# A change to a kernel

A Trainium2 kernel in Tile. Each change is traced through the code before it is run; then its result is given, and at the end why.

## The inputs

From the reference program:

~~~python
D_MODEL = 2048
BATCH = 1
SEQ = 512
DEPTH = 1
DA_HEADS = 4
DA_QK_DIM = 64
DA_V_DIM = 128
Q_BLOCK = 128
HG_HEADS = 6
HG_K_DIM = 128
HG_V_DIM = 128
HG_CHUNK = 16
NSA_HEADS = 6
NSA_KV_HEADS = 2
NSA_GROUP = NSA_HEADS // NSA_KV_HEADS
NSA_DIM = 128
CMP_LEN = 32
CMP_STRIDE = 16
CMP_HIDDEN = 256
SLC_BLOCK = 64
SLC_TOPK = 16
SLC_Q_BLOCK = 64
WINDOW = 512
WIN_Q_BLOCK = 128
FORCE_BONUS = 1.0e4
D_A = DA_HEADS * DA_V_DIM
D_B = HG_HEADS * HG_V_DIM
D_C = NSA_HEADS * NSA_DIM
D_MIX = D_A + D_B + D_C
D_FF = ((8 * D_MODEL // 3 + 255) // 256) * 256
IN_SIZES = (
    DA_HEADS * 2 * DA_QK_DIM, DA_HEADS * 2 * DA_QK_DIM, D_A,
    HG_HEADS * HG_K_DIM, HG_HEADS * HG_K_DIM, D_B, D_B,
    D_C,
    NSA_KV_HEADS * NSA_DIM, NSA_KV_HEADS * NSA_DIM,
    NSA_KV_HEADS * NSA_DIM, NSA_KV_HEADS * NSA_DIM,
    NSA_KV_HEADS * NSA_DIM, NSA_KV_HEADS * NSA_DIM,
    NSA_HEADS * 3,
)
D_IN = sum(IN_SIZES)
kernel_name = "hymba_diffattn_hgrn2_nsa_trunk"
~~~

The reference program's inputs, by name, type and shape:

~~~text
x: float32 [1, 512, 2048]
attn_norm: float32 [1, 2048]
w_in: float32 [1, 2048, 6930]
da_lam_q1: float32 [1, 64]
da_lam_k1: float32 [1, 64]
da_lam_q2: float32 [1, 64]
da_lam_k2: float32 [1, 64]
da_norm: float32 [1, 4, 128]
hg_gamma: float32 [1, 768]
hg_norm: float32 [1, 6, 128]
nsa_pe_k: float32 [1, 32, 128]
nsa_pe_v: float32 [1, 32, 128]
nsa_ck_w1: float32 [1, 4096, 256]
nsa_ck_w2: float32 [1, 256, 128]
nsa_cv_w1: float32 [1, 4096, 256]
nsa_cv_w2: float32 [1, 256, 128]
w_out: float32 [1, 2048, 2048]
ffn_norm: float32 [1, 2048]
w_gate: float32 [1, 2048, 5632]
w_up: float32 [1, 2048, 5632]
w_down: float32 [1, 5632, 2048]
final_norm: float32 [2048]
~~~

## The kernel

This version passes the check below. Parts that the changes do not touch are left out, as marked.

~~~python
from contextlib import ExitStack, nullcontext
import numpy as np
import concourse.bass as bass
import concourse.tile as tile
from concourse import mybir
from concourse._compat import with_exitstack
F32 = mybir.dt.float32
F32R = mybir.dt.float32r
BF16 = mybir.dt.bfloat16
I32 = mybir.dt.int32
AF = mybir.ActivationFunctionType
ALU = mybir.AluOpType
AX = mybir.AxisListType
PSUM = bass.MemoryType.PSUM
P = 128
T = 512
NT = T // P
DM = 2048
KT = DM // P
D_IN = 6930
D_FF = 5632
FT = D_FF // P
LEVELS = (64, 32, 16, 8, 4, 2, 1)
NL = len(LEVELS)
O_AQ, O_AK, O_AV = 0, 512, 1024
O_BF, O_BQ, O_BI, O_BG = 1536, 2304, 3072, 3840
O_CQ, O_KC, O_VC, O_KS, O_VS, O_KW, O_VW = 4608, 5376, 5632, 5888, 6144, 6400, 6656
NCMP = 31
LAM_INIT = 0.2
EPS = 1e-6
NSLOT = 12
STEP, A_STEP = 2560.0, 3840.0
N_D = 3 * 256 + 64
C_ID, C_U, C_D = 0, 128, 384
C_MASK = C_D + N_D
C_CMP = C_MASK + 128
C_PAD = C_CMP + 128
C_ALL = C_PAD + 8
# ... lines 39 to 44 left out
    after = (r > s).astype(np.float32)
# ... lines 46 to 64 left out
def level_masks():
    i = np.arange(P)[:, None]
    return np.concatenate(
        [((i // (2 * m) == np.arange(64 // m)[None, :]) & (i % (2 * m) < m)) for m in LEVELS], axis=1
    ).astype(np.int32)
@with_exitstack
def tile_hymba(ctx: ExitStack, tc: tile.TileContext, x, attn_norm, w_in, q1, k1, q2, k2, da_norm, hg_norm,
# ... lines 72 to 74 left out
    pe, act, dve, pool, sp = nc.tensor, nc.scalar, nc.vector, nc.gpsimd, nc.sync
    ctx.enter_context(tc.manual_schedule(engines={mybir.EngineType.PE}))
    const = ctx.enter_context(tc.tile_pool(name="const", bufs=1))
    big = ctx.enter_context(tc.tile_pool(name="big", bufs=4))
    slots = ctx.enter_context(tc.tile_pool(name="slots", bufs=NSLOT))
    raws = ctx.enter_context(tc.tile_pool(name="raws", bufs=6))
    rings = ctx.enter_context(tc.tile_pool(name="rings", bufs=4))
    pspj = ctx.enter_context(tc.tile_pool(name="pspj", bufs=4, space=PSUM))
    psat = ctx.enter_context(tc.tile_pool(name="psat", bufs=3, space=PSUM))
    psacc = ctx.enter_context(tc.tile_pool(name="psacc", bufs=1, space=PSUM))
    def slot(name):
        return slots.tile([P, 1024], F32, name=name, tag="slot")
    def pj(name):
        return pspj.tile([P, 512], F32, name=name, tag="pj")
    def at(name):
        return psat.tile([P, 512], F32, name=name, tag="at")
    def acc(name):
        return psacc.tile([P, 512], F32, name=name, tag="acc")
    def bank_set(odd, name):
        if odd:
            return [(at if j < 3 else acc)(f"{name}{j}") for j in range(4)]
        return [pj(f"{name}{j}") for j in range(4)]
    def mm(o, l, r, start, stop, **kw):
        return pe.matmul(o, l, r, start=start, stop=stop, **kw)
    def bcast_row(row, n):
        return bass.AP(tensor=row.tensor, offset=row.offset, ap=[[0, P], [1, n]])
    def col_load(dst, row, n):
        sp.dma_start(dst, bass.AP(tensor=row.tensor, offset=row.offset, ap=[[1, P], [P, n]]))
    uid = [0]
    hurry = [True]
    def rush():
        return tc.high_priority() if hurry[0] else nullcontext()
# ... lines 107 to 109 left out
    def step_lane(lane):
        while lane:
            try:
                next(lane[0])
                return True
            except StopIteration:
                lane.pop(0)
        return False
    def tick(ns):
        owed[0] += ns
        while owed[0] > step_ns[0] - 1:
            owed[0] -= step_ns[0]
            for lane in lanes:
                step_lane(lane)
    def drain(lane):
        while step_lane(lane):
            pass
    act.preload_act_table_set("natural_log_exp_and_others")
    ident = const.tile([P, P], F32, name="ident")
    sp.dma_start(ident, ctab[:, C_ID:C_ID + P])
    mhalf = const.tile([P, 4], F32, name="mhalf")
    pool.memset(mhalf, -0.5)
    def rstd_of(dst, ss, n, dim):
        pool.tensor_scalar(dst, ss, 1.0 / dim, EPS, op0=ALU.mult, op1=ALU.add)
        pool.tensor_tensor(dst, dst, mhalf[:, :n], op=ALU.pow)
    def split(hi, lo, src):
        act.activation(hi, src, AF.Copy)
        dve.tensor_tensor(lo, src, hi.bitcast(F32), op=ALU.subtract)
    def new_big(name):
        return [big.tile([P, 4, 2, T], F32R, name=f"{name}{i}", tag="big") for i in range(4)]
    def hi_of(tl, k):
        return tl[k // 4][:, k % 4, 0, :]
    def lo_of(tl, k):
        return tl[k // 4][:, k % 4, 1, :]
    def copy_out(i, dst, src, scale=None):
        if i % 2 == 0:
            act.activation(dst, src, AF.Copy, **({} if scale is None else {"scale": scale}))
        elif scale is None:
            dve.tensor_copy(dst, src)
        else:
            dve.tensor_scalar(dst, src, scale, None, op0=ALU.mult)
    def normed(tt, halves, ss, gain, spool, hns, before=None):
        rs = spool.tile([P, 1], F32, name=f"rs{uid[0]}{tt}", tag="rs", bufs=4)
        rstd_of(rs, ss, 1, DM)
        for hf in range(2):
            if before:
                before(hf)
            dve.scalar_tensor_tensor(hns[hf], halves[hf], rs, gain[:, hf * 1024:(hf + 1) * 1024],
                                     op0=ALU.mult, op1=ALU.mult)
    def to_d_major(tt, b, hns, dst):
        ps = at(f"hps{uid[0]}{tt}{b}")
        for j in range(4):
            o = (b % 2 * 4 + j) * P
            pe.transpose(ps[:, j * P:(j + 1) * P], hns[b // 2][:, o:o + P], ident)
        ts = slice(tt * P, (tt + 1) * P)
        psv = ps.rearrange("p (j t) -> p j t", j=4)
        act.activation(dst[b][:, :, 0, ts], psv, AF.Copy)
        dve.tensor_tensor(dst[b][:, :, 1, ts], psv, dst[b][:, :, 0, ts].bitcast(F32), op=ALU.subtract)
    def wstream(src, kts, col0, n, keep=None, parts=1, step=0):
# ... lines 169 to 171 left out
        for g in range(0, len(kts), per_dma):
            ks = kts[g:g + per_dma]
            uid[0] += 1
            with rush():
                raw = raws.tile([P, 1024], F32, name=f"raw{uid[0]}", tag="raw")
# ... lines 177 to 182 left out
            for a in range(0, len(ks), per):
                kk = ks[a:a + per]
                uid[0] += 1
                with rush():
                    if keep is None:
                        w = rings.tile([P, 2, 512], F32R, name=f"w{uid[0]}", tag="ring")
# ... lines 189 to 195 left out
        ps = banks or [pj(f"{name}{j}") for j in range(n // P)]
# ... lines 197 to 209 left out
    def mm3(ps, ah, al, wh, wl, first, last):
        mm(ps, ah, wh, first, False)
        mm(ps, ah, wl, False, False)
        mm(ps, al, wh, False, last)
    def proj_t(src, col0, n, act_t, evac, name, kts=range(KT), banks=None, of=None, **parts):
        kts = list(kts)
        of = of or (lambda a, k: (hi_of(a, k), lo_of(a, k)))
        ps = banks or [pj(f"{name}{j}") for j in range(NT)]
# ... lines 218 to 229 left out
    def t256_step(ps, act_t, tt, kt, wh, wl):
        c = slice(tt * P, (tt + 1) * P)
        o = ps[tt // 2][:, (tt % 2) * 256:(tt % 2 + 1) * 256]
        ah, al = hi_of(act_t, kt)[:, c], lo_of(act_t, kt)[:, c]
        mm(o, ah, wh, kt == 0 and tt % 2 == 0, False, skip_group_check=True)
        mm(o, ah, wl, False, False, skip_group_check=True)
        mm(o, al, wh, False, kt == KT - 1 and tt % 2 == 1, skip_group_check=True)
    def proj_t256(src, col0, act_t, evac, name):
        ps = [pj(f"{name}{j}") for j in range(2)]
        for kt, wh, wl in wstream(src, range(KT), col0, 256):
            for tt in range(NT):
                t256_step(ps, act_t, tt, kt, wh, wl)
            if kt != KT - 1:
                tick(1280)
        for j in range(2):
            with rush():
                evac(j, ps[j])
        tick(1280)
    w_in2 = w_in[0]
    yT = [None] * KT
    with ExitStack() as p1:
        cb = p1.enter_context(tc.tile_pool(name="cb", bufs=1))
        ysp = p1.enter_context(tc.tile_pool(name="ysp", bufs=12))
        wk = p1.enter_context(tc.tile_pool(name="wk", bufs=1))
        def t2(tag, name, dt=F32):
            return wk.tile([P, 512], dt, name=name, tag=tag, bufs=1)
        def softplus_neg_abs(src, n, name):
            t = wk.tile([P, 512], F32, name=name, tag="lst", bufs=2)[:, :n]
            act.activation(t, src, AF.Abs)
            act.activation(t, t, AF.Exp, scale=-1.0)
            act.activation(t, t, AF.Ln, bias=1.0)
            return t
        pair = lambda s, j: s[:, j * 512:(j + 1) * 512]
        tv = lambda s: s.rearrange("p (t n) -> p t n", n=256)
        def ev_pair(dst):
            return lambda j, ps: copy_out(j, pair(dst, j), ps)
        hT = new_big("hT")
        gain1 = wk.tile([P, DM], F32, name="gain1", tag="KQ", bufs=1)
        xh = [[slot(f"x{tt}{hf}") for hf in range(2)] for tt in range(NT)]
        w0raw = [raws.tile([P, 1024], F32, name=f"raw0{k}", tag="raw") for k in range(4)]
        squares = raws.tile([P, 1024], F32, name="squares", tag="raw")
        grow = [slot(f"gr{hf}")[:1] for hf in range(2)]
        ones = const.tile([1, P], F32, name="ones")
        pool.memset(ones, 1.0)
        def load_x(tt):
            for hf in range(2):
                sp.dma_start(xh[tt][hf], x[0, tt * P:(tt + 1) * P, hf * 1024:(hf + 1) * 1024])
        def load_w0(k):
            sp.dma_start(w0raw[k].rearrange("p (k n) -> p k n", n=256),
                         w_in2[4 * k * P:4 * (k + 1) * P, O_BF:O_BF + 256].rearrange("(k p) n -> p k n", p=P))
        for hf in range(2):
            sp.dma_start(grow[hf], attn_norm[0:1, hf * 1024:(hf + 1) * 1024])
        load_x(0)
        for k in range(4):
# ... lines 284 to 288 left out
        def split_w0(ks, eng):
            for k in ks:
                if k < 12:
                    w = ysp.tile([P, 2, 256], F32R, name=f"w0{k}", tag=f"y{"bc"[k // 6]}{k % 6}", bufs=1)
                else:
                    w = rings.tile([P, 2, 512], F32R, name=f"w0{k}", tag="ring")[:, :, :256]
                r = w0raw[k // 4][:, (k % 4) * 256:(k % 4 + 1) * 256]
                act.activation(w[:, 0], r, AF.Copy)
                eng.tensor_tensor(w[:, 1], r, w[:, 0].bitcast(F32), op=ALU.subtract)
                w0.append(w)
        def prepare_x(tt, gain=None):
            hn = [slot(f"hn{tt}{hf}") for hf in range(2)]
            s2 = wk.tile([P, 2], F32, name=f"s2{tt}", tag="s2", bufs=4)
            for hf in range(2):
                act.activation(squares, xh[tt][hf], AF.Square, accum_out=s2[:, hf:hf + 1])
            ss = wk.tile([P, 1], F32, name=f"ss{tt}", tag="ss", bufs=4)
            pool.tensor_tensor(ss, s2[:, 0:1], s2[:, 1:2], op=ALU.add)
            normed(tt, xh[tt], ss, gain1, wk, hn, gain)
            return hn
        others = {mybir.EngineType.Activation, mybir.EngineType.DVE, mybir.EngineType.Pool}
        with tc.manual_schedule(engines=others):
# ... lines 310 to 312 left out
            def take_gain(hf):
                for q in (2 * hf, 2 * hf + 1):
                    dve.tensor_copy(gain1[:, q * 512:(q + 1) * 512], g[q])
            hn = prepare_x(0, take_gain)
            split_w0(range(12), pool)
            ps0 = [pj(f"pf0{j}") for j in range(2)]
            for tt in range(NT):
# ... lines 320 to 326 left out
                    t256_step(ps0, hT, tt, k, w0[k][:, 0], w0[k][:, 1])
            tri_u = cb.tile([P, 2 * P], F32R, name="tri_u")
            dmat = cb.tile([P, N_D], F32R, name="dmat")
            causal = cb.tile([P, P], BF16, name="causal")
            cmpmask = cb.tile([P, NT, 32], F32, name="cmpmask")
            ident_b = cb.tile([P, P], BF16, name="ident_b")
            lmask = cb.tile([P, 127], I32, name="lmask")
            r = raws.tile([P, 1024], F32, name="draw", tag="raw")
            sp.dma_start(r[:, :N_D], ctab[:, C_D:C_D + N_D])
            dve.tensor_copy(dmat, r[:, :N_D])
            r = raws.tile([P, 1024], F32, name="uraw", tag="raw")
            sp.dma_start(r[:, :2 * P], ctab[:, C_U:C_U + 2 * P])
            sp.dma_start(r[:, 2 * P:3 * P], ctab[:, C_MASK:C_MASK + P])
            sp.dma_start(cmpmask, ctab[:, C_CMP:C_CMP + P].rearrange("p (t n) -> p t n", n=32))
            dve.tensor_copy(tri_u, r[:, :2 * P])
            dve.tensor_copy(causal, r[:, 2 * P:3 * P])
            dve.tensor_copy(ident_b, ident)
            sp.dma_start(lmask, mtab[:, :])
            pads = cb.tile([P, 2, NT], F32, name="pads")
            sp.dma_start(pads, ctab[:, C_PAD:C_PAD + 2 * NT].rearrange("p (a t) -> p a t", a=2))
            dan = cb.tile([P, 4], F32, name="dan")
            col_load(dan, da_norm, 4)
            dve.tensor_scalar(dan, dan, 1.0 - LAM_INIT, None, op0=ALU.mult)
            r = raws.tile([P, 1024], F32, name="lraw", tag="raw")
            lq = r[:, :256].rearrange("p (i d) -> p i d", d=64)
            lp = r[:, 256:384].rearrange("p (i d) -> p i d", d=64)
            for i, v in enumerate((q1, k1, q2, k2)):
                sp.dma_start(lq[:, i, :], bcast_row(v, 64))
            le = cb.tile([P, 2], F32, name="le")
            nlam = cb.tile([P, 1], F32, name="nlam")
            for i in range(2):
                dve.tensor_tensor(lp[:, i, :], lq[:, 2 * i, :], lq[:, 2 * i + 1, :], op=ALU.mult)
            dve.tensor_reduce(le, lp, op=ALU.add, axis=AX.X)
            act.activation(le, le, AF.Exp)
            dve.tensor_tensor(nlam, le[:, 1:2], le[:, 0:1], op=ALU.subtract)
            dve.tensor_scalar(nlam, nlam, LAM_INIT, None, op0=ALU.subtract)
        def b_project(th):
            c0 = th * 256
            LF = slot(f"lf{th}")
# ... lines 366 to 371 left out
            KEY = slot(f"key{th}")
            for j in range(2):
                lf, ky = pair(LF, j), pair(KEY, j)
                t = softplus_neg_abs(lf, 512, f"lsf{th}{j}")
                dve.scalar_tensor_tensor(ky, lf, 0.0, t, op0=ALU.max, op1=ALU.add)
                dve.scalar_tensor_tensor(lf, lf, 0.0, t, op0=ALU.min, op1=ALU.subtract)
                act.activation(ky, ky, AF.Exp, scale=-1.0)
            QT = slot(f"bq{th}")
            proj_d(w_in2, O_BQ + c0, 256, hT, ev_pair(QT), f"pq{th}")
            IV, G = slot(f"bi{th}"), slot(f"bg{th}")
            def ev_ig(tt, ps):
                act.activation(tv(IV)[:, tt], ps[:, :256], AF.Copy)
                dve.tensor_copy(tv(G)[:, tt], ps[:, 256:])
            proj_t(w_in2, O_BI + c0, 512, hT, ev_ig, f"pig{th}", parts=2, step=O_BG - O_BI)
            return LF, KEY, QT, IV, G
        def b_gate(th, G):
            hgn = wk.tile([P, 256], F32, name=f"hgn{th}", tag="hgn", bufs=1)
            sp.dma_start(hgn, bcast_row(hg_norm[0, 2 * th:2 * th + 2], 256))
            for j in range(2):
                g = pair(G, j)
                t = softplus_neg_abs(g, 512, f"lsg{th}{j}")
                dve.scalar_tensor_tensor(t, g, 0.0, t, op0=ALU.min, op1=ALU.subtract)
                act.activation(t, t, AF.Exp)
                dve.tensor_tensor(g, g, t, op=ALU.mult)
                g3 = g.rearrange("p (t n) -> p t n", t=2)
                dve.tensor_tensor(g3, g3, hgn[:, None, :].to_broadcast([P, 2, 256]), op=ALU.mult)
                yield
        def b_prepare(th, hh, tiles):
            head = 2 * th + hh
            hs = slice(hh * P, (hh + 1) * P)
            LF, KEY = tiles[:2]
            lh, ll = t2("lh", f"lh{head}", F32R), t2("ll", f"ll{head}", F32R)
            lf = tv(LF)[:, :, hs]
            for s, h, o in ((lh, slice(0, 64), slice(64, P)), (ll, slice(64, P), slice(0, 64))):
                s = s.rearrange("p (c d) -> p c d", d=P)
                act.activation(s[h], lf[h], AF.Copy)
# ... lines 408 to 418 left out
            for c in range(NT):
                pe.transpose(pst[:, c * P:(c + 1) * P], kyv[:, c], ident)
            kT = t2("kT", f"kT{head}")
            act.activation(kT, pst, AF.Copy)
            yield lh, ll, kd3, kT
        def b_heads(th, tiles):
# ... lines 425 to 431 left out
            for hh in range(2):
                head = 2 * th + hh
                hs = slice(hh * P, (hh + 1) * P)
                lh, ll, kd3, kT = ready
                lh3, ll3 = (a.rearrange("p (c d) -> p c d", d=P) for a in (lh, ll))
                _, _, QT, IV, G = tiles
# ... lines 438 to 440 left out
                ss = wk.tile([P, NT], F32, name=f"bss{head}", tag="bss", bufs=2)
                S = None
                for cp in range(2):
                    KQ = wk.tile([P, 2, NL + 1, P], F32, name=f"KQ{head}{cp}", tag="KQ", bufs=1)
# ... lines 445 to 462 left out
                    dec = wk.tile([P, 2], F32, name=f"dec{head}{cp}", tag="dec", bufs=2)
# ... lines 464 to 469 left out
                    QS = wk.tile([P, 2, 2, P], F32, name=f"QS{head}{cp}", tag="QS", bufs=1)
                    QE, ST = QS[:, 0], QS[:, 1]
# ... lines 472 to 501 left out
                    for ci in range(2):
# ... lines 503 to 507 left out
                        if c < NT - 1:
                            mm(pso[:, P:2 * P], kd3[:, c], ivv[:, c], True, True)
                            Sn = wk.tile([P, P], F32, name=f"S{head}{c}", tag="S", bufs=2)
# ... lines 511 to 515 left out
                            S = Sn
                        act.activation(ot[:, c], pso[:, :P], AF.Copy)
                        jk = wk.tile([P, P], F32, name=f"bj{head}{c}", tag="bj", bufs=1)
# ... lines 519 to 526 left out
                def finish(head=head, ot=ot):
                    psy = at(f"yp{head}")
                    for c in range(NT):
                        pe.transpose(psy[:, c * P:(c + 1) * P], ot[:, c], ident)
                    y = ysp.tile([P, T], F32, name=f"yb{head}", tag=f"yb{head}", bufs=1)
                    act.activation(y, psy, AF.Copy)
                    yT[4 + head] = y
# ... lines 534 to 542 left out
        peT = cb.tile([P, 2, 32], F32, name="peT")
        pe_in = raws.tile([P, 1024], F32, name="peraw", tag="raw")[:32, :256].rearrange("p (i d) -> p i d", i=2)
# ... lines 545 to 550 left out
        KV = [[slot(f"kv{i}{a}") for a in range(2)] for i in range(2)]
        for i in range(2):
            pool.memset(KV[i][1].rearrange("p (l g n) -> p l g n", g=2, n=32)[:, :, :, NCMP:], 0.0)
        def ev_kv(j, ps):
            i, g = divmod(j, 2)
            for a in range(2):
                dve.tensor_tensor(
                    KV[i][a].rearrange("p (l g n) -> p g n l", g=2, n=32)[:, g, :32 - a],
                    ps.rearrange("p (n l) -> p n l", l=16)[:, a:],
                    peT[:, i, None, a * 16:(a + 1) * 16].to_broadcast([P, 32 - a, 16]), op=ALU.add)
        proj_d(w_in2, O_KC, 512, hT, ev_kv, "pkc")
        kcmp = cb.tile([P, 2, 32], F32, name="kcmp")
        vrep = cb.tile([96, 2, P], F32R, name="vrep")
        def compress():
            twice = cb.tile([P, 64], F32, name="twice")
            dve.tensor_tensor(twice, ident[:, :64], ident[:, 64:], op=ALU.add)
            hidT = []
            def prepare(i, lg, raw):
                a, l16 = divmod(2 * lg, 16)
                wh, wl, kv = [ysp.tile([P, 512], F32R, name=f"{t}{i}{lg}", tag=f"yc{(lg % 2) * 3 + n}", bufs=1)
                              for n, t in enumerate(("cwh", "cwl", "ckv"))]
                kv = kv[:, :256].rearrange("p (l s n) -> p l s n", s=2, n=64)
                src = KV[i][a][:, l16 * 64:(l16 + 2) * 64].rearrange("p (l n) -> p l n", n=64)
                split(kv[:, :, 0], kv[:, :, 1], src)
                split(wh, wl, raw[:, (lg % 2) * 512:(lg % 2 + 1) * 512])
                return [t.rearrange("p (l n) -> p l n", l=2) for t in (wh, wl)] + [kv]
            for i, w1 in enumerate((ck_w1, cv_w1)):
# ... lines 578 to 580 left out
                for lg in range(17):
                    nxt = None
                    if lg < 16:
                        if lg % 2 == 0:
                            raw = raws.tile([P, 1024], F32, name=f"w1{i}{lg}", tag="raw")
# ... lines 586 to 602 left out
                ht = cb.tile([P, 2, 2, 32], F32, name=f"hidT{i}")
# ... lines 604 to 636 left out
        VB, CQ = [None, None], []
        def cq(h):
            return CQ[h // 2][:, (h % 2) * T:(h % 2 + 1) * T]
        def ev_cq(base):
            def f(j, ps):
                if (base + j) % 2 == 0:
                    CQ.append(slot(f"cq{len(CQ)}"))
                copy_out(j, cq(base + j), ps, P ** -0.5)
            return f
# ... lines 646 to 650 left out
        gates = cb.tile([P, NT, 18], F32, name="gates")
        def ev_vw(tt, ps):
            act.activation(VB[1][:, tt * 256:(tt + 1) * 256], ps[:, :256], AF.Copy)
            dve.tensor_copy(gates[:, tt, :], ps[:, 256:274])
# ... lines 655 to 660 left out
        KH = wk.tile([P, 2, 2, T], F32R, name="kh", tag="KQ", bufs=1)
        KL = [slots.tile([P, 2, T], F32R, name=f"kl{b}", tag="slot") for b in range(2)]
        for b, col in ((0, O_KS), (1, O_KW)):
            proj_d(w_in2, col, 256, hT, lambda g, ps: split(KH[:, b, g], KL[b][:, g], ps), f"pk{b}")
        drain(lanes[1])
        def softmax_rows(ps, L, pr, nm, z):
            act.activation(pr, ps, AF.Exp, bias=nm, accum_out=z)
        def pr_tile(n):
            return t2(("lh", "ll", "kd")[n % 3], f"pr{n}")
        def st_tile(n):
            return t2(("kT", "ot")[n % 2], f"st{n}")
        npr, nst = [0], [0]
        def new_pr():
            npr[0] += 1
            return pr_tile(npr[0])
        def new_st():
            nst[0] += 1
            return st_tile(nst[0])
        def small(n, tag):
            uid[0] += 1
            return wk.tile([P, n], F32, name=f"{tag}{uid[0]}", tag=tag, bufs=4)
        def c_attention():
            scs = []
            for tp in range(2):
# ... lines 685 to 690 left out
                sc = new_pr()[:, :384].rearrange("p (t h n) -> p t h n", t=2, n=32)
                mk = cmpmask[:, 2 * tp:2 * tp + 2, None, :].to_broadcast([P, 2, 6, 32])
                dve.tensor_tensor(sc, pv, mk, op=ALU.add)
                mx = small(12, "cmx").rearrange("p (t h) -> p t h", t=2)
                dve.tensor_reduce(mx, sc, op=ALU.max, axis=AX.X)
                dve.tensor_scalar(mx, mx, -1e38, None, op0=ALU.max)
                dve.tensor_tensor(sc, sc, mx[:, :, :, None].to_broadcast([P, 2, 6, 32]), op=ALU.subtract)
                act.activation(sc, sc, AF.Exp)
                dve.tensor_reduce(mx, sc, op=ALU.add, axis=AX.X)
                dve.tensor_scalar(mx, mx, 1e-30, None, op0=ALU.max)
                dve.reciprocal(mx, mx)
                gt = gates[:, 2 * tp:2 * tp + 2, :].rearrange("p t (h b) -> p t h b", b=3)[:, :, :, 0]
                dve.tensor_tensor(mx, mx, gt, op=ALU.mult)
                dve.tensor_tensor(sc, sc, mx[:, :, :, None].to_broadcast([P, 2, 6, 32]), op=ALU.mult)
                scs.append(sc)
                yield
            yield
            ptr = [at(f"pctp{g}") for g in range(2)]
            for tp in range(2):
                for t in range(2):
                    for g in range(2):
                        pe.transpose(ptr[g][:96, (2 * tp + t) * P:(2 * tp + t + 1) * P],
                                     scs[tp][:, t, 3 * g:3 * g + 3, :].rearrange("p h n -> p (h n)"), ident)
                yield
            pcT = [t2(f"pc{g}", f"pcT{g}")[:96] for g in range(2)]
# ... lines 716 to 720 left out
            def prepare(h):
                qh = wk.tile([P, T], F32R, name=f"cqh{h}", tag="lst", bufs=2)
                ql = wk.tile([P, T], F32R, name=f"cql{h}", tag=("cql", "QS")[h % 2], bufs=1)
                act.activation(qh, cq(h), AF.Copy)
                dve.tensor_tensor(ql, cq(h), qh.bitcast(F32), op=ALU.subtract)
                ps = ysp.tile([P, T], F32R, name=f"cps{h}", tag=f"yc{h}", bufs=1)[:96]
                j = h % 3
                rows = [slice(32 * r, 32 * r + 32) for r in range(3)]
                own, again, lo = [(0, 2, 1), (1, 2, 0), (2, 0, 1)][j]
                src = pcT[h // 3][rows[own]]
                act.activation(ps[rows[own]], src, AF.Copy)
                pool.tensor_copy(ps[rows[again]], ps[rows[own]])
                dve.tensor_tensor(ps[rows[lo]], src, ps[rows[own]].bitcast(F32), op=ALU.subtract)
                ready[h] = qh, ql, ps
            prepare(0)
            yield
            def scores(h, i, bs):
                g, L, nb = h // 3, (i + 1) * P, len(bs)
                if i == 2 and bs[0] == 0 and h < 5:
                    prepare(h + 1)
                qh, ql, _ = ready[h]
                qh, ql = qh[:, i * P:(i + 1) * P], ql[:, i * P:(i + 1) * P]
                ps = at(f"cs{h}{i}{bs[0]}")
                sv = ps.rearrange("p (b s) -> p b s", b=nb)[:, :, :L]
                kh = KH[:, bs[0]:bs[-1] + 1, g, :L]
                mm(sv, qh, kh, True, False, skip_group_check=True)
                mm(sv, ql, kh, False, False, skip_group_check=True)
                for k, b in enumerate(bs):
                    w = max(L, 256)
                    mm(ps[:, 256 * k:256 * k + w], qh, KL[b][:, g, :w], False, False, skip_group_check=True)
                    mm(sv[:, k, L - P:L], ident_b, causal, False, k == nb - 1, skip_group_check=True)
                nm, z, e0 = small(2, "nm"), small(2, "z"), small(1, "e0")
                dve.tensor_reduce(nm[:, :nb], sv, op=ALU.max, axis=AX.X, negate=True)
                pr = new_pr()
                for k, b in enumerate(bs):
                    if b:
                        dve.tensor_tensor(nm[:, k:k + 1], nm[:, k:k + 1], pads[:, 1, i:i + 1], op=ALU.min)
                        act.activation(e0, nm[:, k:k + 1], AF.Exp)
                    act.activation(pr[:, k * L:(k + 1) * L], sv[:, k], AF.Exp, bias=nm[:, k:k + 1],
                                   accum_out=z[:, k:k + 1])
                    if b:
                        dve.scalar_tensor_tensor(z[:, k:k + 1], e0, pads[:, 0, i:i + 1], z[:, k:k + 1],
                                                 op0=ALU.mult, op1=ALU.add)
                dve.tensor_scalar(z[:, :nb], z[:, :nb], 1e-30, None, op0=ALU.max)
                dve.reciprocal(z[:, :nb], z[:, :nb])
                for k, b in enumerate(bs):
                    dve.tensor_scalar(pr[:, k * L:(k + 1) * L], pr[:, k * L:(k + 1) * L], z[:, k:k + 1],
                                      gates[:, i, 3 * h + 1 + b:3 * h + 2 + b], op0=ALU.mult, op1=ALU.mult)
                return pr
            def values(h, i, bs, st):
                g, qs = h // 3, slice(i * P, (i + 1) * P)
                if i == 0:
                    po[h] = acc(f"co{h}")
                    mm(po[h], vrep[:, g], ready[h][2], True, False)
                for k, b in enumerate(bs):
                    for kt in range(i + 1):
                        mm(po[h][:, qs], VB[b][:, kt * 256 + g * P:kt * 256 + (g + 1) * P],
                           st[:, (k * (i + 1) + kt) * P:(k * (i + 1) + kt + 1) * P],
                           False, i == NT - 1 and b == 1 and kt == i)
                if i == NT - 1 and bs[-1] == 1:
                    y = ysp.tile([P, T], F32, name=f"yc{h}", tag=f"yc{h}", bufs=1)
# ... lines 782 to 784 left out
        def pipeline(units, scores, values, blocks):
            a = b = None
            for u in list(units) + [None, None]:
                na = None if u is None else (u, scores(*u))
                nb = None
                if a is not None:
                    n = blocks(*a[0])
                    uid[0] += 1
                    pt = at(f"pt{uid[0]}")
                    for k in range(n):
                        pe.transpose(pt[:, k * P:(k + 1) * P], a[1][:, k * P:(k + 1) * P], ident)
                    st = new_st()
                    copy_out(uid[0], st[:, :n * P], pt[:, :n * P])
                    nb = (a[0], st)
                if b is not None:
                    values(*b[0], b[1])
                a, b = na, nb
                yield
        lanes[0].append(c_attention())
        AQ, AK, AV = [], [], []
        def ev_a(dst, name, scale=None):
            def f(j, ps):
                if j % 2 == 0:
                    dst.append(slot(f"{name}{j}"))
                copy_out(j, dst[-1][:, (j % 2) * T:(j % 2 + 1) * T], ps, scale)
            return f
# ... lines 811 to 815 left out
        def a_split(h):
            cols = slice((h % 2) * T, (h % 2 + 1) * T)
            q, k = AQ[h // 2][:, cols], AK[h // 2][:, cols]
            tl = [ysp.tile([P, T], F32R, name=f"{t}{h}", tag=f"y{"bc"[h % 2]}{n}", bufs=1)
                  for n, t in enumerate(("aqs0", "aqs1", "aks0", "aks1", "akl"))]
            kl = tl[4]
            for c in range(2):
                qs, ks = tl[c], tl[2 + c]
                a, b = slice(64 * c, 64 * c + 64), slice(64 - 64 * c, P - 64 * c)
                act.activation(qs[a], q[a], AF.Copy)
                act.activation(ks[a], k[a], AF.Copy)
                pool.tensor_copy(ks[b], ks[a])
                dve.tensor_tensor(qs[b], q[a], qs[a].bitcast(F32), op=ALU.subtract)
                dve.tensor_tensor(kl[a], k[a], ks[a].bitcast(F32), op=ALU.subtract)
            return tl
        a_ready = {}
        for k in range(4, KT):
            if k == 10:
                a_ready[0] = a_split(0)
            split(hi_of(mT, k), lo_of(mT, k), yT[k])
        def a_attention():
# ... lines 837 to 839 left out
            def scores(h, i):
                L = (i + 1) * P
                qs = slice(i * P, (i + 1) * P)
                if i == 1 and h < 3:
                    a_ready[h + 1] = a_split(h + 1)
                prs, z = [], small(2, "z")
                for c in range(2):
                    ps = at(f"as{h}{i}{c}")
                    qc, kc, a = a_ready[h][c], a_ready[h][2 + c], slice(64 * c, 64 * c + 64)
                    n = max(L, 256)
                    mm(ps[:, :n], qc[:, qs], kc[:, :n], True, False)
                    mm(ps[:, :n], qc[a, qs], a_ready[h][4][a, :n], False, False)
                    mm(ps[:, L - P:L], ident_b, causal, False, True)
                    nm = small(1, "nm")
                    dve.tensor_reduce(nm, ps[:, :L], op=ALU.max, axis=AX.X, negate=True)
                    pr = new_pr()
# ... lines 856 to 860 left out
                dve.tensor_scalar(p1[:, :L], p1[:, :L], z[:, 1:2], nlam, op0=ALU.mult, op1=ALU.mult)
                dve.scalar_tensor_tensor(p0[:, :L], p0[:, :L], z[:, 0:1], p1[:, :L], op0=ALU.mult, op1=ALU.add)
                return p0
            def values(h, i, st):
                qs = slice(i * P, (i + 1) * P)
                if i == 0:
                    po[h] = acc(f"ao{h}")
                    ots[h] = t2(f"pc{h % 2}", f"aot{h}").rearrange("p (c d) -> p c d", d=P)
                    sss[h] = wk.tile([P, NT], F32, name=f"ass{h}", tag="bss", bufs=2)
                for kt in range(i + 1):
                    mm(po[h][:, qs], st[:, kt * P:(kt + 1) * P],
                       AV[kt // 2][:, (kt % 2) * T + h * P:(kt % 2) * T + (h + 1) * P], kt == 0, kt == i)
                jk = wk.tile([P, P], F32, name=f"aj{h}{i}", tag="bj", bufs=1)
                act.activation(jk, po[h][:, qs], AF.Square, accum_out=sss[h][:, i:i + 1])
                act.activation(ots[h][:, i], po[h][:, qs], AF.Copy)
                if i == NT - 1:
                    rstd_of(sss[h], sss[h], NT, P)
                    for c in range(NT):
                        dve.tensor_scalar(ots[h][:, c], ots[h][:, c], sss[h][:, c:c + 1], None, op0=ALU.mult)
            def finish(h):
                psy = at(f"ayp{h}")
                for c in range(NT):
                    pe.transpose(psy[:, c * P:(c + 1) * P], ots[h][:, c], ident)
                act.activation(hi_of(mT, h), psy, AF.Copy, scale=dan[:, h:h + 1])
                dve.scalar_tensor_tensor(lo_of(mT, h), psy, dan[:, h:h + 1], hi_of(mT, h).bitcast(F32),
                                         op0=ALU.mult, op1=ALU.subtract)
            units = [(h, i) for h in range(4) for i in range(NT)]
            for n, _ in enumerate(pipeline(units, scores, values, lambda h, i: i + 1)):
                h, r = divmod(n - 7, 4)
                if n >= 7 and r == 0:
# ... lines 891 to 896 left out
        X = [[None, None] for _ in range(NT)]
        def xs(tt, cc):
            return X[tt][cc // 2][:, (cc % 2) * 512:(cc % 2 + 1) * 512]
        def ev_x(cc):
            def f(tt, ps):
                dve.tensor_tensor(xs(tt, cc), xs(tt, cc), ps, op=ALU.add)
            return f
        w_out2 = w_out[0]
        step_ns[0] = A_STEP
        for cc in range(4):
            if cc % 2 == 0:
                for tt in range(NT):
                    X[tt][cc // 2] = slot(f"x1_{tt}{cc // 2}")
                    sp.dma_start(X[tt][cc // 2], x[0, tt * P:(tt + 1) * P, cc * 512:(cc + 2) * 512])
            proj_t(w_out2, cc * 512, 512, mT, ev_x(cc), f"po{cc}", kts=range(4, KT))
        drain(lanes[0])
    with ExitStack() as p2:
        hurry[0] = False
        fp = p2.enter_context(tc.tile_pool(name="fp", bufs=1))
        s4 = fp.tile([P, NT, 4], F32, name="s4")
        gain2 = [slot(f"gain2{hf}") for hf in range(2)]
        for hf in range(2):
            sp.dma_start(gain2[hf], bcast_row(ffn_norm[0:1, hf * 1024:(hf + 1) * 1024], 1024))
        FB = 4
        odd = [0]
        def banks(name):
            odd[0] ^= 1
            return bank_set(odd[0], name)
        dr = p2.enter_context(tc.tile_pool(name="dr", bufs=1, space=bass.MemoryType.DRAM))
        Y = [[dr.tile([P, 2, 512], F32, name=f"y{cc}{th}") for th in range(2)] for cc in range(4)]
        def xv(x, tt, cc):
            return x[tt][cc // 2][:, (cc % 2) * 512:(cc % 2 + 1) * 512]
        def ev_add(cc, X, squares):
            def f(tt, ps):
                o = xv(X, tt, cc)
                dve.tensor_tensor(o, o, ps, op=ALU.add)
                if squares:
                    jk = fp.tile([P, 512], F32, name=f"xj{uid[0]}{cc}{tt}", tag="sg", bufs=2)
                    act.activation(jk, o, AF.Square, accum_out=s4[:, tt, cc:cc + 1])
            return f
        def resident(src, rows0, ccs, tiles):
            ws = {}
            for cc, tl in zip(ccs, tiles):
                for kt, wh, wl in wstream(src[rows0:rows0 + 512], range(4), cc * 512, 512, tl):
                    ws[cc, kt] = (wh, wl)
            return ws
        def by_token_tile(ccs, ws, act_of, X, tail, between=None):
            for tt in range(NT):
                c = slice(tt * P, (tt + 1) * P)
                for i, cc in enumerate(ccs):
                    ps = pj(f"bt{uid[0]}{tt}{cc}")
# ... lines 948 to 956 left out
        def total_ss(tt):
            ss = fp.tile([P, 1], F32, name=f"fss{uid[0]}{tt}", tag="fss", bufs=4)
            dve.tensor_reduce(ss, s4[:, tt, :], op=ALU.add, axis=AX.X)
            return ss
        def wide(k):
            return fp.tile([P, 8, 2, 256], F32R, name=k, tag="wo", bufs=2)
        A = {}
        for k in ("A11", "A12", "A22", "S1"):
            tl = big.tile([P, 4, 2, T], F32R, name=k, tag="big")
            A[k] = tl.rearrange("p a h t -> p (a h t)").rearrange("p (k h t) -> p k h t", k=8, h=2)
        def a_of(k, q0, n):
            v = A[k]
            if isinstance(v, list):
                return v[q0 // 2][:, q0 % 2:q0 % 2 + n]
            return v[:, q0:q0 + n]
        hns, s3s = {}, {}
        def tail_norm(tt):
            rs = fp.tile([P, 1], F32, name=f"rs{tt}", tag="rs", bufs=4)
            rstd_of(rs, total_ss(tt), 1, DM)
            hns[tt] = [slot(f"hf{tt}{hf}") if tt >= 2 else
                       fp.tile([P, 1024], F32, name=f"hf{tt}{hf}", tag="xq", bufs=4) for hf in range(2)]
# ... lines 978 to 986 left out
        def later_sums(k):
            for pr in range(2):
                h0a, h0b = hns[pr]
                if k == "S2":
                    dve.tensor_tensor(h0a, hns[pr + 2][0], h0a, op=ALU.subtract)
                else:
                    dve.tensor_tensor(h0b, h0b, h0a, op=ALU.subtract)
        def source(k, pr):
            return {"A11": lambda: hns[pr][0], "A12": lambda: hns[pr][1], "A22": lambda: hns[pr + 2][1],
                    "S1": lambda: hns[pr + 2][0], "S2": lambda: hns[pr][0], "S3": lambda: s3s[pr],
                    "S4": lambda: hns[pr][1]}[k]()
# ... lines 998 to 1015 left out
        NB = D_FF // 512
        class Chunk:
            def __init__(self, w, col, name, C, done, in_place=False):
                self.in_place = in_place
                self.w, self.col, self.name, self.C, self.done = w, col, name, C, done
                self.raw, self.bank, self.ready, self.left = {}, {}, {}, [{"P1", "P2", "P4"}, {"P3", "P5", "P6", "P7"}]
            def load(self, key, kh, nh):
                uid[0] += 1
                t = raws.tile([P, 1024], F32, name=f"raw{uid[0]}", tag="raw")
                c = self.col + nh * P
                sp.dma_start(t.rearrange("p (k n) -> p k n", n=P),
                             self.w[kh * 1024:(kh + 1) * 1024, c:c + P].rearrange("(k p) n -> p k n", p=P))
                self.raw[key] = t
                return t
            def sub(self, out, a, b):
                if out not in self.raw:
                    self.raw[out] = fp.tile([P, 1024], F32, name=f"{out}{self.name}", tag="xq", bufs=4)
                dve.tensor_tensor(self.raw[out], self.raw[a], self.raw[b], op=ALU.subtract)
            def split(self, key, keep=False):
                uid[0] += 1
                hi = rings.tile([P, 1024], F32R, name=f"w{uid[0]}", tag="ring")
                lo = fp.tile([P, 1024], F32R, name=f"lo{uid[0]}", tag="lo", bufs=4)
                split(hi, lo, self.raw[key] if keep else self.raw.pop(key))
                return [t.rearrange("p (k n) -> p k n", n=P) for t in (hi, lo)]
# ... lines 1040 to 1088 left out
            def prepare(self, k):
                self.ready[k] = self.weights(k)
            def product(self, k):
# ... lines 1092 to 1104 left out
                C = self.C
# ... lines 1106 to 1118 left out
        def gate_done(name):
            def f(nh, c):
                sg[nh] = fp.tile([P, 2, 256], F32, name=f"sg{name}{nh}", tag="sg", bufs=2)
                dve.tensor_tensor(sg[nh], c[:, :, :256], c[:, :, 256:], op=ALU.add)
                act.activation(sg[nh], sg[nh], AF.Silu)
            return f
        def up_done(tiles):
            def f(nh, c):
                h = c[:, :, :256]
                dve.tensor_tensor(h, h, c[:, :, 256:], op=ALU.add)
                g = sg.pop(nh)
                dve.tensor_tensor(g, g, h, op=ALU.mult)
                later.append((tiles[nh][:, 0], tiles[nh][:, 1], g.rearrange("p a t -> p (a t)")))
            return f
        later = []
        def do_later():
            while later:
                split(*later.pop(0))
        def aT_of(b):
            t = [aTs[(4 * b + j) % 6] for j in range(FB)]
            if b == NB - 1:
                t[2:] = [v.rearrange("p k h t -> p (k h t)").rearrange("p (h t) -> p h t", h=2) for v in A["S4"][:2]]
            return t
        def down(b, cc):
            aT = aT_of(b)
            last = (b, cc) == (NB - 2, 3)
            if not last:
                with rush():
                    xq = [fp.tile([P, 2, 512], F32, name=f"xq{b}{cc}{th}", tag="xq", bufs=4) for th in range(2)]
# ... lines 1148 to 1165 left out
        def chunks(b, i, both=False):
            col = b * 512 + i // 2 * 256
            if i % 2 == 0:
                return Chunk(wg, col, f"g{b}{i}", None if both else C[0], gate_done(f"{b}{i}"), both)
            return Chunk(wu, col, f"u{b}{i}", None if both else C[0], None if both else up_done(aT_of(b)[i - 1:i + 1]), both)
        ws = resident(w_out2, 0, (2, 3), [fp.tile([P, 4, 2, T], F32R, name=f"wo{cc}", tag="wo", bufs=2) for cc in (2, 3)])
# ... lines 1172 to 1179 left out
        C = [[slots.tile([P, 2, 512], F32, name=f"C{i}{j}", tag="slot") for j in range(2)] for i in range(2)]
        aTs = [slots.tile([P, 2, T], F32R, name=f"aT{j}", tag="slot") for j in range(4)]
        A["S4"] = [slots.tile([P, 2, 2, 256], F32R, name=f"S4{j}", tag="slot") for j in range(4)]
        XF = []
        g.C, u.C = C
        u.done = up_done(aT_of(0)[:2])
        for it in (g, "P1"), ("S1", 0), (g, "P2"), (u, "P1"), (u, "P2"), ("S1", 1), ("sum", "S2"), (g, "P5"), ("S2", 0), \
# ... lines 1187 to 1195 left out
        aTs += [slots.tile([P, 2, T], F32R, name=f"aT{j}", tag="slot") for j in (4, 5)]
        ORDER = ("P1", "d", "P5", "d", "P6", "P2", "d", "P7", "d", "P4", "d", "P3")
        LAST = ("P1", "d", "P5", "d", "P6", "P2", "P7", "X", "P3", "P4", "d", "d")
        for b in range(NB):
            for i in range(2 if b == 0 else 0, 4):
# ... lines 1201 to 1204 left out
                for k in LAST if last else ORDER:
                    if k == "X":
                        xf = [fp.tile([P, 4, 1024], F32, name=f"xf{hf}", tag="wo", bufs=2) for hf in range(2)]
# ... lines 1208 to 1219 left out
        X = XF
# ... lines 1221 to 1223 left out
        def g3(cc):
            return gain3[cc // 2][:, (cc % 2) * 512:(cc % 2 + 1) * 512]
# ... lines 1226 to 1248 left out
_INS = ["x", "attn_norm", "w_in", "da_lam_q1", "da_lam_k1", "da_lam_q2", "da_lam_k2", "da_norm", "hg_norm",
        "nsa_pe_k", "nsa_pe_v", "nsa_ck_w1", "nsa_ck_w2", "nsa_cv_w1", "nsa_cv_w2", "w_out", "ffn_norm",
        "w_gate", "w_up", "w_down", "final_norm"]
def kernel(**inputs):
# ... lines 1253 to 1256 left out
    def put(name, a):
        a = np.ascontiguousarray(a)
        arrays[name] = a
        args.append(nc.dram_tensor(name, a.shape, mybir.dt.from_np(a.dtype), kind="ExternalInput").ap())
# ... lines 1261 to 1264 left out
    args.append(nc.dram_tensor("out_0_dram", (1, T, DM), F32, kind="ExternalOutput").ap())
# ... lines 1266 to 1270 left out
~~~

## The check

Each version is built for the chip and then run in the instruction-level simulator with its race detector on. The run must end, and the outputs must be finite and agree with the reference within bounds. A version can fail by a data race, a semaphore race, a deadlock, NaN or inf, wrong values, a read of memory that it has not written, or a refusal by the build. The simulator fills memory that was never written with NaN and refuses most reads of bytes that still belong to an earlier tile. Tile gives a tile its slot at its first write; tiles of one tag take their slots in the order in which the code first writes them, while other ready work may be reordered; a deadlock over slots is found when the kernel is built.

## Change 1, to the kernel above

~~~diff
--- before.py
+++ after.py
@@ -327,20 +327,17 @@
                     t256_step(ps0, hT, tt, k, w0[k][:, 0], w0[k][:, 1])
             tri_u = cb.tile([P, 2 * P], F32R, name="tri_u")
             dmat = cb.tile([P, N_D], F32R, name="dmat")
-            causal = cb.tile([P, P], BF16, name="causal")
+            causal = cb.tile([P, P], F32, name="causal")
             cmpmask = cb.tile([P, NT, 32], F32, name="cmpmask")
-            ident_b = cb.tile([P, P], BF16, name="ident_b")
             lmask = cb.tile([P, 127], I32, name="lmask")
             r = raws.tile([P, 1024], F32, name="draw", tag="raw")
             sp.dma_start(r[:, :N_D], ctab[:, C_D:C_D + N_D])
             dve.tensor_copy(dmat, r[:, :N_D])
             r = raws.tile([P, 1024], F32, name="uraw", tag="raw")
             sp.dma_start(r[:, :2 * P], ctab[:, C_U:C_U + 2 * P])
-            sp.dma_start(r[:, 2 * P:3 * P], ctab[:, C_MASK:C_MASK + P])
+            sp.dma_start(causal, ctab[:, C_MASK:C_MASK + P])
             sp.dma_start(cmpmask, ctab[:, C_CMP:C_CMP + P].rearrange("p (t n) -> p t n", n=32))
             dve.tensor_copy(tri_u, r[:, :2 * P])
-            dve.tensor_copy(causal, r[:, 2 * P:3 * P])
-            dve.tensor_copy(ident_b, ident)
             sp.dma_start(lmask, mtab[:, :])
             pads = cb.tile([P, 2, NT], F32, name="pads")
             sp.dma_start(pads, ctab[:, C_PAD:C_PAD + 2 * NT].rearrange("p (a t) -> p a t", a=2))
@@ -747,8 +744,9 @@
                 mm(sv, ql, kh, False, False, skip_group_check=True)
                 for k, b in enumerate(bs):
                     w = max(L, 256)
-                    mm(ps[:, 256 * k:256 * k + w], qh, KL[b][:, g, :w], False, False, skip_group_check=True)
-                    mm(sv[:, k, L - P:L], ident_b, causal, False, k == nb - 1, skip_group_check=True)
+                    mm(ps[:, 256 * k:256 * k + w], qh, KL[b][:, g, :w], False, k == nb - 1, skip_group_check=True)
+                own = sv[:, :, L - P:]
+                dve.tensor_tensor(own, own, causal[:, None, :].to_broadcast([P, nb, P]), op=ALU.add)
                 nm, z, e0 = small(2, "nm"), small(2, "z"), small(1, "e0")
                 dve.tensor_reduce(nm[:, :nb], sv, op=ALU.max, axis=AX.X, negate=True)
                 pr = new_pr()
@@ -817,14 +815,14 @@
             cols = slice((h % 2) * T, (h % 2 + 1) * T)
             q, k = AQ[h // 2][:, cols], AK[h // 2][:, cols]
             tl = [ysp.tile([P, T], F32R, name=f"{t}{h}", tag=f"y{"bc"[h % 2]}{n}", bufs=1)
-                  for n, t in enumerate(("aqs0", "aqs1", "aks0", "aks1", "akl"))]
-            kl = tl[4]
+                  for n, t in enumerate(("aqs0", "aqs1", "aks0", "aks1", "akl0", "akl1"))]
             for c in range(2):
-                qs, ks = tl[c], tl[2 + c]
+                qs, ks, kl = tl[c], tl[2 + c], tl[4 + c]
                 a, b = slice(64 * c, 64 * c + 64), slice(64 - 64 * c, P - 64 * c)
                 act.activation(qs[a], q[a], AF.Copy)
                 act.activation(ks[a], k[a], AF.Copy)
                 pool.tensor_copy(ks[b], ks[a])
+                pool.memset(kl[b], 0.0)
                 dve.tensor_tensor(qs[b], q[a], qs[a].bitcast(F32), op=ALU.subtract)
                 dve.tensor_tensor(kl[a], k[a], ks[a].bitcast(F32), op=ALU.subtract)
             return tl
@@ -845,11 +843,11 @@
                 prs, z = [], small(2, "z")
                 for c in range(2):
                     ps = at(f"as{h}{i}{c}")
-                    qc, kc, a = a_ready[h][c], a_ready[h][2 + c], slice(64 * c, 64 * c + 64)
+                    qc, kc, kl = a_ready[h][c], a_ready[h][2 + c], a_ready[h][4 + c]
                     n = max(L, 256)
                     mm(ps[:, :n], qc[:, qs], kc[:, :n], True, False)
-                    mm(ps[:, :n], qc[a, qs], a_ready[h][4][a, :n], False, False)
-                    mm(ps[:, L - P:L], ident_b, causal, False, True)
+                    mm(ps[:, :n], qc[:, qs], kl[:, :n], False, True)
+                    dve.tensor_tensor(ps[:, L - P:L], ps[:, L - P:L], causal, op=ALU.add)
                     nm = small(1, "nm")
                     dve.tensor_reduce(nm, ps[:, :L], op=ALU.max, axis=AX.X, negate=True)
                     pr = new_pr()
~~~

### Trace

1. The hunks, in order.
- Constants: `causal` becomes F32 [P, P], `ident_b` goes, the mask columns of `ctab` are loaded straight into `causal`, and two DVE copies go. Pool `cb`, and tile `r` ("uraw", tag "raw").
- `c_attention.scores`: the `ident_b` x `causal` matmul goes, `stop` moves to the `KL` matmul, and a DVE add in PSUM on `own` comes in (tag "at").
- `a_split`: one `kl` tile becomes two ("akl0", "akl1"), so tags yb5 and yc5 are added, with `pool.memset(kl[b], 0.0)`.
- `a_attention.scores`: the second matmul takes all 128 rows, the mask matmul goes, and a DVE add in PSUM comes in.

2. Constants. Who writes `causal` before its first read? `sp.dma_start(causal, ctab[:, C_MASK:C_MASK + P])`: source [128, 128], destination [128, 128]. The same table is loaded into the F32 tile `ident` by `sp.dma_start(ident, ctab[:, C_ID:C_ID + P])`, so no cast takes place. That matters because the Trainium skill's DMA page allows casting only on the GpSimd path. Columns 256 to 383 of "uraw" are now unwritten; the only printed read left is `dve.tensor_copy(tri_u, r[:, :2 * P])`, columns 0 to 255, so no unwritten byte is read.

3. Space in `cb`: 128 x 4 = 512 bytes per partition now, against 256 + 256 for the two BF16 tiles before. Growth is zero.

4. Does any printed line still use `ident_b`? The two uses, in the two `scores`, are both removed by the diff. Parts of `a_attention` and `c_attention` are left out; nothing printed points to a third use.

5. `c_attention.scores`, shapes. First trip i = 0: L = 128. With two branches, nb = 2, `sv` is ps viewed [P, 2, 256] cut to [P, 2, 128]; `own = sv[:, :, L - P:]` is columns 0 to 127 of each half. At i = 1, L = 256: columns 128 to 255 of each half. With nb = 1 at i = 2, L = 384: `sv` is [P, 1, 384], `own` is 256 to 383. Last, i = 3: 384 to 511. The old target was `sv[:, k, L - P:L]` for each k: identical columns. `causal[:, None, :].to_broadcast([P, nb, P])` matches [P, nb, 128]. The old product of an identity and `causal` is `causal` itself, so the same amount is added, now in fp32.

6. Is the bank complete when DVE reads it? `mm(sv, qh, kh, True, ...)` clears the bank's bits and writes; `ql` accumulates; each `KL` matmul adds to [256k, 256k + w). For i = 0, w = 256 > L, so columns 128 to 255 were not written by the first two; their bits are clear and they are overwritten, and nobody reads them. `k == nb - 1` gives stop on the last `KL` matmul, k = 1 or k = 0. The DVE add depends on all of these through the tile `ps`. No later matmul adds to this `ps`, so the skill's warning that has_written ignores VectorE writes does not bite.

7. Is the DVE add legal? One tensor input is in PSUM (`own`), one in SBUF (`causal`), and the output is 4-byte in PSUM. The skill's PSUM page allows at most one PSUM tensor input and requires 4-byte writes; both hold. Input and output are the same addresses in the same order. The next instructions, `dve.tensor_reduce(nm[:, :nb], sv, ...)` on DVE and the `AF.Exp` on ScalarE, read what it writes; Tile's dependence tracking orders a same-engine read too.

8. Does the name `own` collide? `prepare(h)` has `own, again, lo = ...` as its own locals, and `scores` assigns a separate local. Closed.

9. `a_split`, tags. Head 0: `"bc"[0]` gives yb0 to yb5. Who holds yb5 at that point? `y = ysp.tile([P, T], F32, name=f"yb{head}", tag=f"yb{head}", bufs=1)` with head 5, stored as yT[9]. The caller loop runs k = 4 to 15 with `if k == 10: a_ready[0] = a_split(0)`, so `split(..., yT[9])` at k = 9 comes earlier in the code and yb5 can be released. Had the call been at k = 9 it would have waited on itself; it is not.

10. Head 1: yc0 to yc5, called in `scores(0, 1)`. The yc5 holder is c head 5's y, split at k = 15, before `a_attention`. Head 2 takes yb again at `scores(1, 1)`; head 0's last matmuls are in `scores(0, 3)`, two units earlier. Head 3 takes yc at `scores(2, 1)`, after `scores(1, 3)`. `values` reads `st` and `AV`, not these tiles. Slot size is 512 x 4 = 2048 bytes in each use, and both tags existed already, so no space is added.

11. Who writes every byte of `kl`? c = 0: a = 0:64 by the DVE subtract, b = 64:128 by the memset. c = 1: a = 64:128, b = 0:64. All 128 rows are covered, 512 columns each. The halves are disjoint and both precede the matmul's read of the tile.

12. Is the memset legal for Pool? The target is SBUF, which GpSimd may write; the start partitions are 64 and 0. The dtype is F32R: Pool already writes F32R with `pool.tensor_copy(ks[b], ks[a])`, and zero is exact in any rounding. Whether a memset with an F32R output is accepted, and counted as a rounded producer of a matmul operand, the Trainium skill does not say. This stays a residual risk, with no printed line against it.

13. `a_attention.scores` arithmetic. `qc` holds high q in a and low q in b; `kc` holds high k in both halves. The first matmul gives qh·kh + ql·kh. The second now gives qh·kl from rows a plus ql·0 from rows b, equal to the old half-row product as long as ql is finite, and `q[a] - qs[a]` is finite. The index `a_ready[h][4 + c]` is 4 or 5 of a list of six.

14. Flags and mask: start on [:n], stop on the same [:n], a closed group. i = 0: n = 256, L = 128, mask on 0 to 127; columns 128 to 255 are unread by `ps[:, :L]`. i = 3: mask on 384 to 511. The add again has one PSUM input. The removed local `a` has no printed later use; five lines after `new_pr()` are left out.

15. Could the new DVE step close a cycle over the three "at" banks? No new `at` tile is taken; the chain PE, DVE add, DVE reduce, ScalarE exp only lengthens. The PE transposes of unit u are coded one trip after its scores, so PE waits on work that needs nothing later from PE.

16. Weighing: operands, shapes, flags, tags and writers all agree with the earlier arithmetic. The riskiest new access is tag yb5 in `a_split(0)`, closed by `if k == 10` following the split of yT[9]; the F32R memset is the only open point of legality. The forecast is a version that ends with values within bounds.

Verdict before the run: it passes the check (chance of passing: 83 in 100).

### Result

The version was refused by the build.

~~~text
AssertionError: memset: ap has dtype dt.float32r, which MEMSET cannot write (the compiler back end fails NEFF generation with NCC_IXCG864, an ISA check); memset a float32 bitcast of the access pattern instead, ap.bitcast(dt.float32), which fills it with the constant's float32 bits (a float32r matmul truncates the low 12 mantissa bits of whatever the tile holds)
  line 1265, in kernel: tile_hymba(tc, *args)
  line 832, in tile_hymba: a_ready[0] = a_split(0)
  line 825, in a_split: pool.memset(kl[b], 0.0)
~~~

## Trying a fix

Step 12 left this point open. The message's dtype float32r is that of `akl0` at the first `pool.memset(kl[b], 0.0)`, line 825, called from `a_ready[0] = a_split(0)`, line 832. The repair fills the same rows through a float32 view; zero has identical bits and needs no rounding.

~~~diff
--- before.py
+++ after.py
@@ -823,5 +823,5 @@
                 act.activation(ks[a], k[a], AF.Copy)
                 pool.tensor_copy(ks[b], ks[a])
-                pool.memset(kl[b], 0.0)
+                pool.memset(kl[b].bitcast(F32), 0.0)
                 dve.tensor_tensor(qs[b], q[a], qs[a].bitcast(F32), op=ALU.subtract)
                 dve.tensor_tensor(kl[a], k[a], ks[a].bitcast(F32), op=ALU.subtract)
~~~

The memset now has a float32 output over the same rows and columns, the form that the message itself prescribes, and the bitcast of such a slice is already used on `qs[a]` and `ks[a]`. Tags, space and order stay as they were. What remains is a second fault that the refusal hid: tags yb5 and yc5 in the release order, or the longer chain over the "at" banks. The earlier steps find neither, so passing is likely. Chance of passing: 88 in 100.

The patched version passed the check.

The run confirms that the build accepts a float32 view as the memset's output and that values stay within bounds; the patched version was not run on a chip. The patch cures the fault: the same zeros land in the same rows, and nothing of the change or its overlap is given up. The rest of the change was tested together with this line. No other printed memset fills a float32r tile.

## Why change 1 failed

The rule comes from the message: MEMSET cannot write float32r, whatever the value. The list in `a_split` builds every tile with `ysp.tile([P, T], F32R, ...)`, so the view handed to the memset had that dtype. Before the change no printed memset filled such a tile: the single `kl` was written and read only in its halves `a`, so it needed no zeros.

On a chip. The build refuses this version, so no program exists and nothing reaches a chip.

The trace in hindsight. Step 12 reached the deciding point but did not settle it. It named the memset and the dtype, asked "Whether a memset with an F32R output is accepted", and left it as a residual risk. It leaned on `pool.tensor_copy(ks[b], ks[a])`, which shows only that a copy may write F32R.

The printed code held a hint. Before the change each printed memset, `pool.memset(mhalf, -0.5)`, `pool.memset(ones, 1.0)` and the one on `KV`, filled an F32 tile, while the printed writes to F32R tiles were activations, copies and subtractions. That pattern raises the suspicion without proving the rule; someone who knows the builder's rule can apply it to this line.

Step 16 ranked this open point below tag yb5, which step 9 had already closed, and its forecast of a passing run was wrong. Step 9's aside that a call at k = 9 "would have waited on itself" does not follow from the printed code: the split of `yT[9]` needs nothing from `a_split(0)`, and no printed manual schedule holds ScalarE or VectorE to code order there, so that split could run first and release yb5. The patched version keeps the rest of the change, and step 13's arithmetic stands.

To carry over. When a change adds a memset, look up the dtype of the access pattern it fills: float32r is refused by the build even for zero, a float32 bitcast of the same bytes is accepted, and a copy that writes float32r elsewhere does not show that a memset may.
